# A change to a kernel

A Trainium2 kernel in raw Bass. Each change is traced through the code before it is run; then its result is given, and at the end why.

## The inputs

From the reference program:

~~~python
D_MODEL = 2048
BATCH = 1
SEQ = 256
DEPTH = 1
SGU_WIDTH = D_MODEL // 2
SGU_CHUNK = 128
SGU_GROUPS = 8
SGU_GROUP_DIM = SGU_WIDTH // SGU_GROUPS
HY_WIDTH = D_MODEL // 2
HY_ORDER = 2
HY_SHORT = 3
HY_EMB = 33
HY_BANDS = (HY_EMB - 1) // 2
HY_FILTER_HIDDEN = 64
HY_DIRS = 2
HY_DECAY_TARGET = 1e-2
HY_FAST_DECAY = 0.3
HY_SLOW_DECAY = 1.5
HY_FILTER_INIT_SCALE = 0.05
N_BRANCHES = 2
D_FF = 4 * D_MODEL
IN_WIDTH = 2 * SGU_WIDTH + (HY_ORDER + 1) * HY_WIDTH + N_BRANCHES * D_MODEL
N_MOD = 6
DEEPNORM_ALPHA = (2.0 * DEPTH) ** 0.25
DEEPNORM_BETA = (8.0 * DEPTH) ** -0.25
LN_EPS = 1e-5
DEPTH_2 = 2
N_MIXERS = 4
WIDTH = D_MODEL
EPS = 1e-6
CONV_WIDTH = 31
HG_HEAD_DIM = 128
HG_HEADS = WIDTH // HG_HEAD_DIM
HG_CHUNK = 64
DA_HEAD_DIM = 128
DA_HEADS = WIDTH // (2 * DA_HEAD_DIM)
DA_V_DIM = 2 * DA_HEAD_DIM
ROPE_THETA = 500000.0
ROPE_DIM = DA_HEAD_DIM // 4
Q_BLOCK = 128
FN_GROUPS = 8
FN_GROUP_DIM = WIDTH // FN_GROUPS
N_CONV = len(range(0, DEPTH_2, N_MIXERS))
def setup_inputs(seed=0):
    out = dict(first_inputs(seed))
    for name, value in second_inputs(seed + 1).items():
        if name != "x":
            out[name + "_2"] = value
    return out
def setup_inputs(seed=0):
    import zlib
    import numpy as np
    out = dict(_drawn_inputs(seed))
    spreads = {}
    factors = {'b_ada': 5.045,
     'b_in': 8.0,
     'sgu_ln_g': 8.0,
     'sgu_ln_b': 41.454,
     'sgu_b': 8.0,
     'hy_conv_b': 8.0,
     'hy_w1': 5.436,
     'hy_b1': 8.0,
     'hy_w2': 4.649,
     'hy_b2': 8.0,
     'hy_freq': 8.0,
     'hy_w3': 4.556,
     'b_o': 5.813,
     'b_m1': 8.0,
     'b_m2': 5.63,
     'conv_norm_2': 3.957,
     'conv_dw_b_2': 2.985,
     'conv_ln_g_2': 5.181,
     'conv_ln_b_2': 5.761,
     'hgrn_o_norm_2': 46.968,
     'hgrn_norm_2': 3.548,
     'hgrn_lb_fwd_2': 3.014,
     'hgrn_lb_bwd_2': 3.115}
    for name, (base, spread) in spreads.items():
        noise = np.random.default_rng([zlib.crc32(name.encode()), seed]).standard_normal(out[name].shape)
        drawn = base * np.exp(spread * noise) if base else spread * noise
        out[name] = __import__('jax').numpy.asarray(drawn.astype(out[name].dtype))
    for name, factor in factors.items():
        out[name] = (out[name] * factor).astype(out[name].dtype)
    return out
~~~

## The kernel

This version passes the check below. Parts that the changes do not touch are left out, as marked.

~~~python
import math
from collections import deque
from contextlib import ExitStack
import numpy as np
import concourse.bass as bass
from concourse import mybir
F32 = mybir.dt.float32
F32R = mybir.dt.float32r
U8 = mybir.dt.uint8
ACT = mybir.ActivationFunctionType
ALU = mybir.AluOpType
P = 128
T = 256
D = 2048
ALPHA = 2.0 ** 0.25
RING = 4
NSPLIT = 4
NTRIPLE = 9
NEARLY = 3
ZH, ZU, ZV, ZG = 16, 0, 8, 40
def columns():
    at, off = {}, 0
    for name, n in (("c", 16), ("b_ada", 96), ("b_in", 72), ("sgu_ln_g", 8), ("sgu_ln_b", 8),
                    ("hy_conv_w", 72), ("hy_conv_b", 24), ("hy_skip", 16), ("b_o", 16),
                    ("ln1_g", 16), ("ln1_b", 16), ("b_m1", 64), ("b_m2", 16), ("ln2_g", 16), ("ln2_b", 16),
                    ("conv_norm_2", 16), ("conv_dw_2", 31 * 16), ("conv_dw_b_2", 16), ("conv_ln_g_2", 16),
                    ("conv_ln_b_2", 16), ("hgrn_norm_2", 16), ("hgrn_lb_fwd_2", 32), ("hgrn_lb_bwd_2", 32),
                    ("hgrn_o_norm_2", 1)):
        at[name] = (off, n)
        off += n
    return at, off
COLS, NCOLS = columns()
def shape_constants():
    f = np.float32
    L = T
# ... lines 36 to 60 left out
class Program:
    def __init__(self, nc, sem):
        self.nc = nc
        self.sem = sem
        self.queue = {e: [] for e in ("PE", "ACT", "DVE", "POOL", "SP")}
        self.now = {}
        self.count = {}
        self.phase("p0")
    def phase(self, name):
        for e in ("PE", "ACT", "DVE", "POOL"):
            self.now[e] = self.sem(f"{name}_{e}")
            self.count[self.now[e].name] = 0
    def op(self, engine, fn, *waits, signal=True):
        token = None
        if signal:
            s = self.now[engine]
            self.count[s.name] += 1
            token = (s, self.count[s.name])
        self.queue[engine].append((flat(waits), fn, token and (token[0], 1)))
        return token
    def dma(self, engine, sem, out, in_, *waits):
        self.count[sem.name] = self.count.get(sem.name, 0) + 16
        token = (sem, self.count[sem.name])
        self.queue[engine].append((flat(waits), lambda e: e.dma_start(out, in_), (sem, 16)))
        return token
    def emit(self, engine, eng):
        known = {}
        for waits, fn, inc in self.queue[engine]:
            for s, v in waits:
                if known.get(s.name, 0) < v:
                    eng.wait_ge(s, v)
                    known[s.name] = v
            if fn is None:
                continue
            ins = fn(eng)
            if inc:
                ins.then_inc(*inc)
def flat(waits):
    out = []
    for w in waits:
        if w is None:
            continue
        if isinstance(w, list):
            out += flat(w)
        else:
            out.append(w)
    return out
def build(nc, d, out):
    ctx = ExitStack()
    with ctx:
        _build(nc, ctx, d, out)
def _build(nc, ctx, d, out):
    def sb(name, shape, dt=F32):
        return ctx.enter_context(nc.sbuf_tensor(name, shape, dt))
    def sem(name):
        return ctx.enter_context(nc.semaphore(name))
    pr = Program(nc, sem)
    op, dma = pr.op, pr.dma
# ... lines 119 to 121 left out
    with nc.sbuf_tensor("Ah", [P, 16, T], F32R) as Ah, nc.sbuf_tensor("Al", [P, 16, T], F32R) as Al:
        pass
    AF = sb("AF", [P, 2, 4096])
    with nc.sbuf_tensor("Bh", [P, 32, T], F32R) as Bh, nc.sbuf_tensor("Bl", [P, 32, T], F32R) as Bl:
        pass
    BF = sb("BF", [P, 64, T])
    XR = sb("XR", [P, 16, T])
    vec = sb("vec", [P, NCOLS])
    mod = sb("mod", [P, 96])
# ... lines 131 to 133 left out
    tmpA = [sb(f"tmpA{i}", [P, T]) for i in range(4)]
    misc = sb("misc", [P, 5760])
    ps = [ctx.enter_context(nc.psum_tensor(f"ps{i}", [P, 512], F32)) for i in range(8)]
    def col(name, i=0):
        o = COLS[name][0] + i
        return vec[:, o:o + 1]
# ... lines 140 to 146 left out
    KC = [k_tok, t_ones]
    order = []
    def stream(name, n, parts=(0, 1)):
        for part in parts:
            order.append((name, n, part))
# ... lines 152 to 183 left out
    arrived, slot_of, half_ready, half_free = {}, {}, {}, {}
    def load():
        while ring_free and st["dma"] < len(order):
            j = st["dma"]
            name, n, part = order[j]
            i, freed = ring_free.popleft()
            slot_of[j] = i
            arrived[j] = dma("SP", s_ring[i], ring[i][:], d[name][n][:, 8 * part:8 * part + 8, :], freed)
            st["dma"] += 1
    def split_upto(i):
        while st["split"] <= min(i, len(order) - 1):
            h = st["split"]
            load()
            if h not in arrived or (h >= NSPLIT and (h - NSPLIT) not in half_free):
                return
            src = ring[slot_of[h]][:]
            hi, lo = wh[h % NSPLIT], wl[h % NSPLIT]
            freed = half_free.get(h - NSPLIT)
            t1 = op("ACT", lambda e, hi=hi, src=src: e.copy(hi[:], src), arrived[h], freed)
            t2 = op("DVE", lambda e, hi=hi, lo=lo, src=src: e.tensor_tensor(lo[:], src, hi[:].bitcast(F32), ALU.subtract),
                    arrived[h], t1, freed)
            half_ready[h] = [t1, t2]
            ring_free.append((slot_of[h], [t1, t2]))
            st["split"] += 1
            load()
# ... lines 209 to 211 left out
    def run_later(part):
        if part == 0:
            todo = list(later)
            del later[:]
            for f in todo:
                f()
            for g in tasks:
                next(g, None)
        for g in list(ticks):
            if next(g, 0) == 0:
                ticks.remove(g)
    def flush():
        while later:
            todo = list(later)
            del later[:]
            for f in todo:
                f()
    def mm_block(dst, kind, rhs, first, last, *waits, halves_of=(0, 1), hold=None):
# ... lines 230 to 237 left out
            def tile(k, h=h, part=part, hi=hi, lo=lo, last_half=last_half):
                xh, xl, xw = rhs(8 * part + k)
                w0 = [half_ready[h], xw, list(waits)] if k == 0 else [xw]
                s0 = first and part == halves_of[0] and k == 0
                for n, (a, x) in enumerate(((hi, xh), (hi, xl), (lo, xh))):
                    t = op("PE", lambda e, a=a, x=x, s=s0 and n == 0, z=last_half and k == 7 and n == 2:
                           e.matmul(dst, a[:, k, :], x, start=s, stop=z),
                           w0 if n == 0 else [], signal=(k == 7 and n == 2))
                if k == 7:
                    half_free[h] = st["done"] = t
                return t
# ... lines 249 to 254 left out
        return tok
    def split_operand(hi, lo, src, *waits, low="POOL"):
        t1 = op("ACT", lambda e: e.copy(hi, src), *waits)
        t2 = op(low, lambda e: e.tensor_tensor(lo, src, hi.bitcast(F32), ALU.subtract), t1)
        return [t1, t2]
    main_free = [None, None, None]
    st["bank"] = 0
    def bank():
        st["bank"] = (st["bank"] + 1) % 3
        return st["bank"]
    tmp_free = [None] * 4
    st["tmp"] = 0
    def tmp():
        st["tmp"] = (st["tmp"] + 1) % 4
        return st["tmp"]
    def lagged(hi, lo, ready, low, *free):
        pend = []
        def high(i, x, t):
            pend[i][2] = op("ACT", lambda e: e.copy(hi(i), tmpA[x][:]), t, *free)
        def rest(i, x, t):
            ready[i] = tmp_free[x] = [t, op(low(i), lambda e: e.tensor_tensor(
                lo(i), tmpA[x][:], hi(i).bitcast(F32), ALU.subtract), t, *free)]
        def push(i, x, t):
            pend.append([i, x, t])
            if i >= 1:
                high(*pend[i - 1])
            if i >= 2:
                rest(*pend[i - 2])
            if i == 15:
                high(*pend[15])
                rest(*pend[14])
                rest(*pend[15])
        return push
    Ahi, Alo = lambda i: Ah[:, i, :], lambda i: Al[:, i, :]
    def Bop(ready, base=0):
        return lambda k: (Bh[:, base + k, :], Bl[:, base + k, :], ready[base + k])
    def Aop(ready):
        return lambda k: (Ah[:, k, :], Al[:, k, :], ready[k])
# ... lines 293 to 295 left out
    t_cond = op("DVE", lambda e: e.tensor_tensor(cnd[:], condx, vec[:, COLS["c"][0]:COLS["c"][0] + 16], ALU.mult), t)
# ... lines 297 to 302 left out
    def ada_load():
        j = ada["at"]
        if j >= 192:
            return
        i = j % len(ada_slots)
        ada_here[j] = dma("SP", s_ada[i], ada_slots[i], d["w_ada"][j // 2].rearrange("p a b -> p (a b)")[
            :, 1024 * (j % 2):1024 * (j % 2) + 1024], ada_free[i])
        ada["at"] += 1
    def ada_add(acc):
        j = ada["n"]
        w = ada_slots[j % len(ada_slots)]
        k = j % 16
        if k == 0:
            t = op("DVE", lambda e: e.tensor_scalar(acc, w, cnd[:, 0:1], None, ALU.mult), ada_here[j],
                   t_cond, ada["read"].get(id(acc)))
        else:
            t = op("DVE", lambda e: e.scalar_tensor_tensor(acc, w, cnd[:, k:k + 1], acc, ALU.mult, ALU.add),
                   ada_here[j], ada["last"][id(acc)])
        ada["last"][id(acc)] = ada_free[j % len(ada_slots)] = t
        ada["n"] += 1
        if k == 15:
            g = j // 16
            def reduce():
                bk = bank()
                for c in range(8):
                    tp = op("PE", lambda e, c=c: e.matmul(ps[bk][:, c:c + 1], acc[:, c * P:c * P + P], ones[:, 0, 0:1],
                                                          start=True, stop=True), t, main_free[bk], KC, signal=c == 7)
                ada["read"][id(acc)] = tp
                o = COLS["b_ada"][0] + 8 * g
                main_free[bk] = ada["mod"] = op("DVE", lambda e: e.tensor_tensor(
                    mod[:, 8 * g:8 * g + 8], ps[bk][:, 0:8], vec[:, o:o + 8], ALU.add), tp, KC)
            later.append(reduce)
    def ada_next(acc, upto):
        if ada["n"] < upto:
            ada_load()
            ada_add(acc)
# ... lines 339 to 352 left out
    def filter_loads(names):
        for name in names:
            dst = {"k_dft": dft, "k_feats": feats, "hy_w1": w1, "hy_w2": w2, "hy_b": hb, "hy_w3": w3,
                   "k_window": win}[name]
            fw[name] = dma("SP", s_f[name], dst, d[name], t_cond if name == "k_dft" else None)
    kscr = nc.dram_tensor("kscr", [2, 4, P, 1024], F32, kind="Internal").ap()
    TWO_PI = 2.0 * math.pi
# ... lines 360 to 362 left out
    MAGIC = 12582912.0
    def sine_layer(dst, pre, bcol, *waits):
        t = op("DVE", lambda e: e.tensor_scalar(ha, pre, hb[:, bcol:bcol + 1], hb[:, 2:3], ALU.add, ALU.mult), *waits)
        rel = t
        t = op("DVE", lambda e: e.tensor_scalar(hn, ha, 1.0 / TWO_PI, MAGIC, ALU.mult, ALU.add), t)
        t = op("DVE", lambda e: e.tensor_scalar(hn, hn, MAGIC, None, ALU.subtract), t)
        for c in (C1, C2, C3):
            t = op("DVE", lambda e, c=c: e.scalar_tensor_tensor(ha, hn, -c, ha, ALU.mult, ALU.add), t)
        t = op("DVE", lambda e: e.tensor_scalar(ha, ha, 3.1415925, -3.1415925, ALU.min, ALU.max), t)
        return op("ACT", lambda e: e.activation(dst, ha, ACT.Sin), t), rel
    def filters():
# ... lines 374 to 381 left out
        t2, rel = sine_layer(h2, ps[4][0:64, 0:256], 1, t)
# ... lines 383 to 385 left out
        done = []
        pend = []
        i = 0
        def windowed():
            t, tt, n, b, u = pend.pop(0)
            free[u] = op("DVE", lambda e: e.tensor_tensor(
                hw[:, tt, n * 512:n * 512 + 512], ps[b][:], win[:, tt, (n % 2) * 512:(n % 2) * 512 + 512],
                ALU.mult), t, fw["k_window"])
            done.append(free[u])
# ... lines 395 to 410 left out
        for c in range(4):
            for tt in range(2):
                f = hw[:, tt, c * 512:c * 512 + 512]
                g = hw[:, tt, 2048 + c * 512:2048 + c * 512 + 512]
                tm = tms[(2 * c + tt) % 4]
                ta = op("DVE", lambda e, f=f, g=g, tm=tm: e.tensor_tensor(tm, f, g, ALU.subtract), done[-1],
                        over[-4:-3])
                tb = op("POOL", lambda e, f=f, g=g: e.tensor_tensor(f, f, g, ALU.add), ta)
                tc = op("ACT", lambda e, g=g, tm=tm: e.copy(g, tm), tb)
                hsd[c // 2] += [tb, tc]
# ... lines 421 to 426 left out
        for o in range(2):
            for q in range(4):
                u = (4 * o + q) % 2
                parts = []
                for ri in range(2):
                    b = 3 + i % 3
                    for m in range(2):
                        for tt in range(2):
                            src = hw[:, tt, ri * 2048 + o * 1024 + q * 256:ri * 2048 + o * 1024 + q * 256 + 256]
                            t = op("PE", lambda e, b=b, m=m, tt=tt, ri=ri, src=src: e.matmul(
                                ps[b][:, m * 256:m * 256 + 256], dft[:, 2 * ri + tt, m * P:m * P + P], src,
                                start=tt == 0, stop=tt == 1), [hsd[o], free[i % 3], fw["k_dft"]] if m + tt == 0 else [],
                                signal=(m + tt == 2))
                    free[i % 3] = op("ACT", lambda e, b=b, u=u, ri=ri: e.copy(
                        ksb[:, u, ri * 512:ri * 512 + 512], ps[b][:]), t, kfree[u], done[-1])
                    parts.append(free[i % 3])
                    i += 1
                    yield
                kfree[u] = dma("POOL", s_scr[u], kscr[o, q], ksb[:, u, :], parts)
        filters.done = [kfree[0], kfree[1], free]
        filters.stored = kfree[1]
    accs = [AF[:, 0, 1024 * i:1024 * i + 1024] for i in range(2)]
    s_x = sem("s_x")
    filter_loads(("k_feats", "hy_w1", "hy_w2", "hy_b"))
    fg = None
    for j in range(7):
        ada_load()
    for j in range(64):
        if ada["at"] < 64:
            ada_load()
        if j == 1:
            filter_loads(("hy_w3",))
        if j == 3:
            filter_loads(("k_window",))
        if j == 12:
            filter_loads(("k_dft",))
            t_mask = dma("SP", sem("s_mask"), maskf, d["k_masks"])
        if j == 30:
            t_mask = op("DVE", lambda e: e.tensor_copy(masks[:], maskf), t_mask)
        if j == 40:
            t_x = dma("SP", s_x, XR[:].rearrange("p a b -> p (a b)"), d["x"])
        ada_add(accs[(j // 16) % 2])
        if j == 1:
            fg = filters()
        if fg:
            next(fg, None)
        if j == 52:
            load()
        if j == 58:
            split_upto(NSPLIT - 1)
        if j % 16 == 3:
            flush()
    flush()
    for _ in fg:
        pass
    ada_slots[:], ada_free[:], s_ada[:] = ada_slots[6:], ada_free[6:], s_ada[6:]
    t_mod1 = op("DVE", lambda e: e.tensor_scalar(mod[:, 16:32], mod[:, 16:32], 1.0, None, ALU.add), ada["mod"])
    acc1 = XR[:, 4:8, :].rearrange("p a b -> p (a b)")
    acc2 = misc[:, 2048:3072]
    pr.phase("p1")
    split_upto(NSPLIT - 1)
    ada_load()
    h_ready = {}
    push = lagged(Ahi, Alo, h_ready, lambda i: "POOL" if i % 3 == 1 else "DVE")
    for k in range(16):
        i = tmp()
        if k % 4 == 3:
            t = op("ACT", lambda e, k=k, i=i: e.activation(tmpA[i][:], XR[:, k, :], ACT.Identity, bias=mod[:, k:k + 1],
                                                           scale=mod[:, 16 + k:17 + k]), t_x, t_mod1, tmp_free[i])
        else:
            t = op("DVE", lambda e, k=k, i=i: e.tensor_scalar(tmpA[i][:], XR[:, k, :], mod[:, 16 + k:17 + k],
                                                              mod[:, k:k + 1], ALU.mult, ALU.add), t_x, t_mod1,
                   tmp_free[i])
        push(k, i, t)
    zh = lambda i: BF[:, i, :]
    uu = lambda i: BF[:, 24 + i, :]
    vv = lambda i: BF[:, 32 + i, :]
    gate = lambda i: BF[:, 40 + i, :] if i < 24 else XR[:, i - 16, :]
    pad = [misc[:, 2048 + 260 * i:2048 + 260 * i + 258] for i in range(2)]
    padz = [op("DVE", lambda e, i=i, c=c: e.memset(pad[i][:, c:c + 1], 0.0), t_mask) for i in range(2) for c in (0, 257)]
    pad_free = [None, None]
    zh_ready, u_ready, v_ready, g_ready = {}, {}, {}, {}
    BI = lambda n: col("b_in", n)
    filt_free = filters.done
    def conv_chain(i, src, taps, dst, bias_ap, *waits):
        w = [col("hy_conv_w", 24 * j + i) for j in range(3)]
        t = op("DVE", lambda e: e.tensor_scalar(dst, src[:, 0:256], w[0], bias_ap, ALU.mult, ALU.add), *waits)
        for j in (1, 2):
            t = op("DVE", lambda e, j=j: e.scalar_tensor_tensor(dst, src[:, j:j + 256], w[j], dst, ALU.mult, ALU.add), t)
        return t
    ut = misc[:, 2600:3112].rearrange("p (a c) -> p a c", a=2)
    yr = misc[:, 3112:3624]
    yi = misc[:, 3624:4136]
    t1b = misc[:, 4136:4648]
    khat = XR[:, 0:4, :].rearrange("p a b -> p (a b)")
    s_k = sem("s_k")
    t_h_all = [h_ready[i] for i in range(16)]
    def hyena():
        k_free = t_h_all
        ut_free = yr_free = None
        bfree = {4: None, 5: None, 6: None, 7: None}
        for o in range(2):
            for q in range(4):
                tk = dma("POOL", s_k, khat, kscr[o, q], filters.stored, filters.done, k_free, t_h_all)
                for tt in range(2):
                    for c in range(2):
                        t = op("PE", lambda e, tt=tt, c=c, q=q: e.transpose(
                            ps[4][:, tt * 256 + c * P:tt * 256 + c * P + P], zh(2 * q + c)[:, tt * P:tt * P + P],
                            ident[:]), [zh_ready[2 * q], zh_ready[2 * q + 1], bfree[4], KC], signal=tt + c == 2)
                bfree[4] = t_ut = op("ACT", lambda e: e.copy(ut.rearrange("p a c -> p (a c)"), ps[4][:]), t, ut_free)
                yield
                toks = []
                for ri in range(2):
                    for m in range(2):
                        for tt in range(2):
                            t = op("PE", lambda e, ri=ri, m=m, tt=tt: e.matmul(
                                ps[5 + ri][:, m * 256:m * 256 + 256], dft[:, 2 * ri + tt, m * P:m * P + P],
                                ut[:, tt, :], start=tt == 0, stop=tt == 1), [t_ut, bfree[5 + ri], fw["k_dft"]],
                                signal=m + tt == 2)
                    toks.append(t)
                ut_free = toks[-1]
                kr, ki = khat[:, 0:512], khat[:, 512:1024]
                a = op("DVE", lambda e: e.tensor_tensor(yr, ps[5][:], kr, ALU.mult), toks[0], tk, yr_free)
                b = op("DVE", lambda e: e.tensor_tensor(t1b, ps[6][:], ki, ALU.mult), toks[1])
                a = op("DVE", lambda e: e.tensor_tensor(yr, yr, t1b, ALU.subtract), a, b)
                c = op("DVE", lambda e: e.tensor_tensor(yi, ps[5][:], ki, ALU.mult), a)
                bfree[5] = c
                b = op("DVE", lambda e: e.tensor_tensor(t1b, ps[6][:], kr, ALU.mult), a)
                bfree[6] = b
                k_free = b
                c = op("DVE", lambda e: e.tensor_tensor(yi, yi, t1b, ALU.add), c, b)
# ... lines 558 to 570 left out
                    t2 = op("DVE", lambda e, i=i, ch=ch, x=x, o=o: e.scalar_tensor_tensor(
                        tmpA[x][:], zh(i), col("hy_skip", 8 * o + i), ps[7][:, ch * 256:ch * 256 + 256],
                        ALU.mult, ALU.add), t, tmp_free[x])
                    bfree[7] = t2
                    t3 = op("DVE", lambda e, i=i, x=x, o=o: e.tensor_tensor(zh(i), tmpA[x][:], zh(8 * (o + 1) + i),
                                                                          ALU.mult), t2, zh_ready[8 * (o + 1) + i])
# ... lines 577 to 579 left out
        hyena.bfree = bfree
    def ln_mean(i, n, row, tile, bankap, ready, free, out):
        out["mean"] = op("PE", lambda e: e.matmul(bankap, ones[:, row, :], tile, start=i == 0, stop=i == n - 1),
                         ready, KC, free)
    sm = sb("sm", [P, 16])
    t_eps = [op("DVE", lambda e, j=j, v=v: e.memset(sm[:, j:j + 1], v)) for j, v in enumerate((1e-5, 1e-6))]
    def square_sums(bk, i, n, row, sq, *waits):
        return op("PE", lambda e: e.matmul(ps[bk][:, 0:256], ones[:, row, :], sq, start=i == 0, stop=i == n - 1), *waits)
    def rsqrt_rows(bk, scale, eps, dst, *waits):
        eps = sm[:, 0:1] if eps == 1e-5 else sm[:, 1:2]
        t = op("ACT", lambda e: e.activation(dst, ps[bk][:, 0:256], ACT.Sqrt, scale=scale, bias=eps), t_eps, *waits)
        yield
        rsqrt_rows.done = op("DVE", lambda e: e.reciprocal(dst, dst), t)
    def layer_norm(group, tiles, n, gs, row, eps, sq, stat, mean, vb, t_mean, ready, var_free, after):
        sqf = [None, None]
        subs = []
        for g in range(n // gs):
            ap = group(g)
            sa = sq[g % 2]
            bc = mean.unsqueeze(1).to_broadcast([P, gs, T])
            ts = op("DVE", lambda e, ap=ap, bc=bc: e.tensor_tensor(ap, ap, bc, ALU.subtract), t_mean,
                    [ready[i] for i in range(g * gs, g * gs + gs)])
            subs.append(ts)
            tq = op("ACT", lambda e, ap=ap, sa=sa: e.activation(sa.rearrange("p (a b) -> p a b", a=gs), ap, ACT.Square),
                    ts, sqf[g % 2])
            for i in range(gs):
                t = square_sums(vb, g * gs + i, n, row, sa[:, i * T:i * T + T], tq, var_free)
            sqf[g % 2] = t
            if (g * gs) % 4 == 0:
                yield
        layer_norm.mean_free = subs[-1]
        yield from rsqrt_rows(vb, 1.0, eps, stat, t, subs)
        layer_norm.var_free = t = rsqrt_rows.done
        for i in range(n):
            t2 = op("DVE", lambda e, i=i: e.tensor_tensor(tiles(i), tiles(i), stat, ALU.mult), t, subs[i // gs], sqf)
            after(i, t2)
            if i % 4 == 3:
                yield
        layer_norm.stat_free = t2
# ... lines 619 to 624 left out
    vstat = {}
    def sgu():
        vn = {}
        def after(i, t):
            vn[i] = op("DVE", lambda e: e.tensor_scalar(vv(i), vv(i), col("sgu_ln_g", i), col("sgu_ln_b", i),
                                                        ALU.mult, ALU.add), t)
# ... lines 631 to 654 left out
                t3 = op("DVE", lambda e, x=x, g=g: e.tensor_tensor(
                    tmpA[x][:].rearrange("p (a b) -> p a b", a=2),
                    ps[3][:, 256:512].rearrange("p (a b) -> p a b", a=2),
                    bsb[g % 2].unsqueeze(1).to_broadcast([P, 2, P]), ALU.add), t2, tb, tmp_free[x])
                bf = t_add[g] = t3
                u_ready[g] = tmp_free[x] = op("DVE", lambda e, x=x, g=g: e.tensor_tensor(
                    uu(g), uu(g), tmpA[x][:], ALU.mult), t3, u_ready[g])
                yield
        sgu.done = bf
    ada["read"][id(acc1)] = t_h_all
    for i, n in enumerate(n_in):
# ... lines 666 to 690 left out
        if i == 40:
            tasks.append(sgu())
        ada_next(acc1, 144)
    t_in_done = st["done"]
    for g in tasks:
        for _ in g:
# ... lines 697 to 701 left out
    bo, bm2, l1g, l1b = (COLS[n][0] for n in ("b_o", "b_m2", "ln1_g", "ln1_b"))
    t_gb1 = op("DVE", lambda e: e.tensor_tensor(gb[:, 0:16], mod[:, 32:48], vec[:, bo:bo + 16], ALU.mult), ada["mod"])
    pr.phase("p2")
    ab = {}
    ab_hi = {}
    for k in range(17):
# ... lines 708 to 710 left out
        if k >= 1:
            src, w, t1 = ab_hi[k - 1]
            ab[k - 1] = [t1, op("DVE" if k % 3 else "POOL", lambda e, k=k - 1, src=src: e.tensor_tensor(
                Al[:, k, :], src, Ah[:, k, :].bitcast(F32), ALU.subtract), t1, w, t_in_done)]
    ab_all = [ab[k] for k in range(16)]
    ada["read"][id(acc2)] = [ab_all, sgu.done, hyena.bfree[7]]
    m_ready = {}
    for n in range(16):
        bk = bank()
        ya, yb = ps[bk][:, 0:256], ps[bk][:, 256:512]
        mm_block(ya, "w_ab", Aop(ab), True, True, main_free[bk], halves_of=(0,))
        t = mm_block(yb, "w_ab", Aop(ab), True, True, halves_of=(1,))
        x, y = tmp(), tmp()
        t1 = op("DVE", lambda e, x=x, ya=ya, n=n: e.tensor_tensor(tmpA[x][:], ya, gate(n), ALU.mult), t, g_ready[n],
                tmp_free[x])
        t2 = op("DVE", lambda e, y=y, yb=yb, n=n: e.tensor_tensor(tmpA[y][:], yb, gate(16 + n), ALU.mult),
                g_ready[16 + n], tmp_free[y])
        main_free[bk] = t2
        t3 = op("DVE", lambda e, x=x, y=y: e.tensor_tensor(tmpA[x][:], tmpA[x][:], tmpA[y][:], ALU.add), t1, t2)
        tmp_free[y] = t3
        m_ready[n] = tmp_free[x] = split_operand(Bh[:, n, :], Bl[:, n, :], tmpA[x][:], t3, ab_all)
        ada_next(acc1 if ada["n"] < 144 else acc2, 160)
    flush()
    t_x = dma("POOL", sem("s_x2"), XR[:].rearrange("p a b -> p (a b)"), d["x"], t2, sgu.done, hyena.bfree[7],
              ada["read"][id(acc1)])
    xr_ready = {}
    def residual(kind, rhs, n, blocks, scale, bias, alpha, *waits):
        bk = bank()
        dst = ps[bk][:, 0:256]
        for i in range(blocks):
            t = mm_block(dst, kind, rhs[i], i == 0, i == blocks - 1, main_free[bk])
        x = tmp()
        if bias is None:
            t = op("ACT", lambda e: e.activation(tmpA[x][:], dst, ACT.Identity, scale=scale), t, tmp_free[x], list(waits[1:]))
        else:
            t = op("ACT", lambda e: e.activation(tmpA[x][:], dst, ACT.Identity, scale=scale, bias=bias), t,
                   tmp_free[x], list(waits[1:]))
        main_free[bk] = t
        t = op("DVE", lambda e: e.scalar_tensor_tensor(XR[:, n, :], XR[:, n, :], alpha, tmpA[x][:], ALU.mult, ALU.add),
               t, waits[0])
        tmp_free[x] = xr_ready[n] = t
    lnst = {}
    mean_ap = ps[7][:, 0:256]
    xg = lambda g: XR[:, 4 * g:4 * g + 4, :]
    xt = lambda i: XR[:, i, :]
    lsq = [misc[:, 1024 * i:1024 * i + 1024] for i in range(2)]
    rstd = statb[:, 0:256]
    def mean_later(n, free, tile=xt, ready=xr_ready):
        later.append(lambda: ln_mean(n, 16, 2, tile(n), mean_ap, ready[n], free, lnst))
    for n in range(16):
        residual("w_o", [Bop(m_ready)], n, 1, mod[:, 32 + n:33 + n], gb[:, n:n + 1], ALPHA, t_x, t_gb1)
        mean_later(n, hyena.bfree[7])
        ada_next(acc2, 160)
    flush()
    t = op("DVE", lambda e: e.tensor_scalar(mod[:, 64:80], mod[:, 64:80], 1.0, None, ALU.add), ada["mod"])
    t_gp = op("DVE", lambda e: e.tensor_tensor(gp[:, 0:16], vec[:, l1g:l1g + 16], mod[:, 64:80], ALU.mult), t)
    t = op("DVE", lambda e: e.tensor_tensor(gp[:, 16:32], vec[:, l1b:l1b + 16], mod[:, 64:80], ALU.mult), t)
    t_gp = [t_gp, op("DVE", lambda e: e.tensor_tensor(gp[:, 16:32], gp[:, 16:32], mod[:, 48:64], ALU.add), t)]
    t_wo_done = st["done"]
    a_ready = {}
    push1 = lagged(Ahi, Alo, a_ready, lambda i: "POOL" if i % 3 == 1 else "DVE", t_wo_done)
    def after1(i, t):
        x = tmp()
        if i % 2:
            t1 = op("DVE", lambda e: e.tensor_scalar(tmpA[x][:], XR[:, i, :], gp[:, i:i + 1], gp[:, 16 + i:17 + i],
                                                     ALU.mult, ALU.add), t, t_gp, tmp_free[x])
        else:
            t1 = op("ACT", lambda e: e.activation(tmpA[x][:], XR[:, i, :], ACT.Identity, scale=gp[:, i:i + 1],
                                                  bias=gp[:, 16 + i:17 + i]), t, t_gp, tmp_free[x])
        xr_ready[i] = t1
        push1(i, x, t1)
# ... lines 782 to 784 left out
    def late_gain():
        for i in range(16):
            xr_ready[i] = op("POOL", lambda e, i=i: e.tensor_scalar(XR[:, i, :], XR[:, i, :], col("ln1_g", i),
                                                                    col("ln1_b", i), ALU.mult, ALU.add), xr_ready[i])
            yield
    pr.phase("p4")
    tasks.append(late_gain())
    b_free = t_wo_done
    for half in range(2):
        r_ready = {}
        for n in range(32):
            bk = bank()
            dst = ps[bk][:, 0:256]
            t = mm_block(dst, "w_m1", Aop(a_ready), True, True, main_free[bk])
            x = tmp()
            t = op("ACT", lambda e, x=x, dst=dst, n=n, half=half: e.activation(
                tmpA[x][:], dst, ACT.Relu, bias=col("b_m1", 32 * half + n)), t, tmp_free[x])
            main_free[bk] = t
            t = op("DVE", lambda e, x=x: e.tensor_tensor(tmpA[x][:], tmpA[x][:], tmpA[x][:], ALU.mult), t)
            r_ready[n] = tmp_free[x] = split_operand(Bh[:, n, :], Bl[:, n, :], tmpA[x][:], t, b_free)
            ada_next(acc2, 192)
        flush()
        if half == 0:
            del tasks[:]
            for i in range(2):
                ring_free.append((RING + i, ada_free[i]))
            t_gb2 = op("DVE", lambda e: e.tensor_tensor(gb[:, 16:32], mod[:, 80:96], vec[:, bm2:bm2 + 16], ALU.mult),
                       ada["mod"])
        for n in range(16):
            rhs = [Bop(r_ready, 0), Bop(r_ready, 16)]
            residual("w_m2", rhs, n, 2, mod[:, 80 + n:81 + n], gb[:, 16 + n:17 + n] if half == 0 else None,
                     ALPHA if half == 0 else 1.0, xr_ready[n], t_gb2)
            if half:
                mean_later(n, layer_norm.mean_free)
        b_free = st["done"]
    flush()
    def square(i, ready, free):
        k = i % 2
        tq = op("ACT", lambda e: e.activation(lsq[0][:, k * T:k * T + T], XR[:, i, :], ACT.Square), ready,
                square.free[k])
        square.free[k] = lnst["mean"] = square_sums(7, i, 16, 2, lsq[0][:, k * T:k * T + T], tq, free)
    square.free = [None, None]
    def rms(gain, ready, a_free):
        for _ in rsqrt_rows(7, 1.0, 1e-6, rstd, lnst["mean"], layer_norm.stat_free):
            pass
        t = rms.bank_free = rsqrt_rows.done
        made = {}
        push = lagged(Ahi, Alo, made, lambda i: "POOL" if i % 3 == 1 else "DVE", a_free)
        for i in range(16):
            x = tmp()
            t2 = op("DVE", lambda e, i=i, x=x: e.scalar_tensor_tensor(tmpA[x][:], XR[:, i, :], col(gain, i),
                                                                    rstd, ALU.mult, ALU.mult), t,
                    tmp_free[x], ready[i])
            push(i, x, t2)
        return made
    def after2(i, t):
        xr_ready[i] = op("ACT", lambda e: e.activation(XR[:, i, :], XR[:, i, :], ACT.Identity, scale=col("ln2_g", i),
                                                       bias=col("ln2_b", i)), t)
        square(i, xr_ready[i], layer_norm.mean_free)
    for _ in layer_norm(xg, xt, 16, 4, 2, 1e-5, lsq, rstd, mean_ap, 6, lnst["mean"], xr_ready,
                        layer_norm.var_free, after2):
        pass
    pr.phase("p6")
    a_ready = rms("conv_norm_2", xr_ready, b_free)
    cpad = [misc[:, 2048 + 288 * i:2048 + 288 * i + 286] for i in range(2)]
    cacc = [misc[:, 2624 + 256 * i:2880 + 256 * i] for i in range(2)]
    pacc = [misc[:, 3136 + 256 * i:3392 + 256 * i] for i in range(2)]
    NTMP = 6
    ptmp = [misc[:, 3648 + 256 * i:3904 + 256 * i] for i in range(NTMP)]
    pt_free = [None] * NTMP
    st["pt"] = 0
    NPOOL = 14
    cz = [op("DVE", lambda e, i=i, c=c: e.memset(cpad[i][:, c:c + 15], 0.0), xr_ready[15]) for i in range(2)
          for c in (0, 271)]
    cz += [rms.bank_free]
    cp_free = [None, None]
    y_ready, sz_ready = {}, {}
    def taps(n, tv):
        cp, ca, pa, o = cpad[n % 2], cacc[n % 2], pacc[n % 2], BF[:, n, :]
        tap = lambda j: col("conv_dw_2", 16 * j + n)
        free = cp_free[n % 2]
        nd = 31 - NPOOL
        acc = {}
        tp = None
        steps = 6
        for step in range(steps):
            for j in range(nd + NPOOL * step // steps, nd + NPOOL * (step + 1) // steps):
                y, w = pa, [tv, free]
                if tp is not None:
                    st["pt"] = (st["pt"] + 1) % NTMP
                    y, w = ptmp[st["pt"]], [tv, pt_free[st["pt"]]]
                t1 = op("ACT", lambda e, y=y, j=j: e.activation(y, cp[:, j:j + 256], ACT.Copy, scale=tap(j)), w)
                if tp is None:
                    tp = t1
                else:
                    tp = pt_free[st["pt"]] = op("POOL", lambda e, y=y: e.tensor_tensor(pa, pa, y, ALU.add), t1, tp)
            for j in range(nd * step // steps, nd * (step + 1) // steps):
                if j == 0:
                    acc[0] = op("DVE", lambda e: e.tensor_scalar(o, cp[:, 0:256], tap(0), col("conv_dw_b_2", n),
                                                                 ALU.mult, ALU.add), tv, b_free)
                elif j == 1:
                    acc[1] = op("DVE", lambda e: e.tensor_scalar(ca, cp[:, 1:257], tap(1), None, ALU.mult), tv, free)
                else:
                    a = ca if j % 2 else o
                    acc[j % 2] = op("DVE", lambda e, a=a, j=j: e.scalar_tensor_tensor(
                        a, cp[:, j:j + 256], tap(j), a, ALU.mult, ALU.add), acc[j % 2])
            if step == steps - 1:
                ta = op("DVE", lambda e: e.tensor_tensor(o, o, ca, ALU.add), acc[0], acc[1])
                y_ready[n] = cp_free[n % 2] = op("POOL", lambda e: e.tensor_tensor(o, o, pa, ALU.add), ta, tp)
            yield
        yield
        yield
        ln_mean(n, 16, 2, o, mean_ap, y_ready[n], rms.bank_free, lnst)
    c_ready = {}
    def conv_norm():
        for _ in range(4):
            yield
        yield from layer_norm(lambda g: BF[:, 4 * g:4 * g + 4, :], lambda i: BF[:, i, :], 16, 4, 2, 1e-6, lsq,
                              rstd, mean_ap, 6, lnst["mean"], y_ready, layer_norm.var_free,
                              c_ready.__setitem__)
    for n in n_cv:
        bk = bank()
        dst = ps[bk][:, 0:256]
        t = mm_block(dst, "conv_w_in_2", Aop(a_ready), True, True, main_free[bk])
        if 16 <= n < 32:
            xb = tmp()
            t_sig = op("ACT", lambda e, xb=xb, dst=dst: e.activation(tmpA[xb][:], dst, ACT.Sigmoid), t, tmp_free[xb])
            main_free[bk] = t_sig
        elif n < 16:
            t = op("DVE", lambda e, cp=cpad[n % 2], dst=dst, xb=xb: e.tensor_tensor(cp[:, 15:271], dst, tmpA[xb][:],
                                                                                  ALU.mult),
                   t, t_sig, cp_free[n % 2], cz)
            main_free[bk] = tmp_free[xb] = t
            ticks.append(taps(n, t))
        else:
            xs = tmp()
            t = op("ACT", lambda e, xs=xs, dst=dst: e.activation(tmpA[xs][:], dst, ACT.Sigmoid), t, tmp_free[xs])
            main_free[bk] = tmp_free[xs] = sz_ready[n - 32] = op("DVE", lambda e, n=n, xs=xs, dst=dst: e.tensor_tensor(
                BF[:, n - 16, :], tmpA[xs][:], dst, ALU.mult), t, b_free)
            if n == 32 + NTRIPLE + 1:
                ticks.append(conv_norm())
    for g in ticks:
        for _ in g:
            pass
    del ticks[:]
    t_cv_done = st["done"]
    y_norm = c_ready
    c_ready = {}
    push = lagged(lambda i: Bl[:, i, :], lambda i: Bl[:, 16 + i, :], c_ready, lambda i: "POOL" if i % 3 == 1 else "DVE",
                  b_free)
    made = {}
    for i in range(18):
        if i < 16:
            x = tmp()
            made[i] = x, op("ACT", lambda e, i=i, x=x: e.activation(
                tmpA[x][:], BF[:, i, :], ACT.Silu, scale=col("conv_ln_g_2", i), bias=col("conv_ln_b_2", i)), y_norm[i],
                tmp_free[x])
        if 1 <= i <= 16:
            x, t = made[i - 1]
            t = op("DVE", lambda e, i=i - 1, x=x: e.tensor_tensor(tmpA[x][:], tmpA[x][:], BF[:, 16 + i, :], ALU.mult), t,
                   sz_ready[i - 1])
            push(i - 1, x, t)
    def add_to_x(n, dst, t):
        return op("DVE", lambda e: e.tensor_tensor(XR[:, n, :], XR[:, n, :], dst, ALU.add), t, xr_ready[n])
    def add_residual(kind, rhs, n):
        bk = bank()
        dst = ps[bk][:, 0:256]
        t = mm_block(dst, kind, rhs, True, True, main_free[bk])
        main_free[bk] = xr_ready[n] = add_to_x(n, dst, t)
    a_ready = {}
    push8 = lagged(Ahi, Alo, a_ready, lambda i: "DVE", t_cv_done)
    def next_operand(n):
        square(n, xr_ready[n], [layer_norm.mean_free, layer_norm.var_free])
        x = tmp()
        push8(n, x, op("ACT", lambda e: e.activation(tmpA[x][:], XR[:, n, :], ACT.Copy, scale=col("hgrn_norm_2", n)),
                       xr_ready[n], tmp_free[x]))
    for n in range(16):
        add_residual("conv_w_out_2", lambda k: (Bl[:, k, :], Bl[:, 16 + k, :], c_ready[k]), n)
        later.append(lambda n=n: next_operand(n))
    flush()
    t_co_done = st["done"]
    pr.phase("p8")
    for _ in rsqrt_rows(7, 1.0, 1e-6, rstd, lnst["mean"], layer_norm.stat_free):
        pass
    t_rms = rsqrt_rows.done
    lbt = misc[:, 512:640]
    t_lb = []
    for k, name in enumerate(("hgrn_lb_fwd_2", "hgrn_lb_bwd_2")):
        o = COLS[name][0]
        dif = misc[:, 640 + 16 * k:656 + 16 * k]
        t = op("DVE", lambda e, o=o, dif=dif: e.tensor_tensor(dif, vec[:, o + 16:o + 32], vec[:, o:o + 16],
                                                              ALU.subtract), t_co_done)
        for s, sign in enumerate((1.0, -1.0)):
            t_lb.append(op("ACT", lambda e, k=k, s=s, sign=sign, dif=dif: e.activation(
                lbt[:, 32 * k + 16 * s:32 * k + 16 * s + 16], dif, ACT.Sigmoid, scale=sign), t))
    one_row = misc[:, 768:1024]
    t_one = op("DVE", lambda e: e.memset(one_row, 1.0), t_co_done)
# ... lines 982 to 999 left out
    def head(hd, r):
# ... lines 1001 to 1003 left out
        E = [slot(u, 6, 2), slot(u, 8, 2)]
        Kp = [slot(u, 10 + i) for i in range(3)]
        Qp = [slot(u, 13 + i) for i in range(3)]
        A = slot(u, 4, 2).rearrange("p (a s t) -> p a s t", a=2, s=2)
        V = slot(u, 3)
        e_free = [None, free["E", u]]
        kq_free = [free["q", u]] * 3
        diff, made, score, done = {}, {}, {}, []
# ... lines 1012 to 1023 left out
                    ts.append(op("DVE", lambda e, a0=a0, a1=a1, k=k, s=s: e.tensor_tensor(
                        Ev[:, k, :, s, :], a0, a1, ALU.subtract), r["e0"], r["e1"], e_free[v]))
# ... lines 1026 to 1029 left out
                t = op("POOL", lambda e: e.tensor_tensor(Kp[w], kk[0], kk[1], ALU.add), r["k0"], r["k1"], kq_free[w])
# ... lines 1031 to 1037 left out
                tq.append(op("POOL", lambda e, dst=split(dst, h), src=split(src, h), k=k, s=s: e.tensor_tensor(
                    dst[:, :, s, :], src[:, :, s, :], Ev[:, k, :, s, :], ALU.mult), t, r["q"], r["k0"], r["k1"],
                    kq_free[w]))
            e_free[v] = free["E", u] = tq
            made[li] = Kp[w], Qp[w], tq
        def scores(li):
            h, b = halvings[li], 4 + li % 3
            Ku, Qu, tq = made[li]
            for s in range(2):
                x = 1 - s if h == 128 else s
                t = op("PE", lambda e, s=s, x=x, Ku=Ku, Qu=Qu: e.matmul(
                    ps[b][:, s * P:s * P + P], Ku[:, s * P:s * P + P], Qu[:, x * P:x * P + P], start=True, stop=True),
                    tq, bank_last[b])
            score[li] = kq_free[li % 3] = free["q", u] = t
        def place(li):
            h, b = halvings[li], 4 + li % 3
            if h == 128:
                t = op("ACT", lambda e: e.copy(slot(u, 5), ps[b][:, 0:256]), score[li], free["o", u])
            else:
                mk = masks[:, li - 1, :].unsqueeze(1).to_broadcast([P, 2, P])
                pv = ps[b][:, 0:256].rearrange("p (s t) -> p s t", s=2)
                t = op("DVE", lambda e: e.copy_predicated(A[:, 0, :, :], mk, pv), score[li], t_mask, done)
            done.append(t)
            bank_last[b] = t
# ... lines 1062 to 1064 left out
            r[f"e{k}"] = e_free[0] = op("DVE", lambda e, k=k: e.tensor_tensor_scan(
                ecum[u][k][:, 1:257], one_row, slot(u, 6 + k), 0.0, ALU.mult, ALU.add), t_ln, t_one, t_e0,
                free["e", u])
        LAG = 4
# ... lines 1069 to 1171 left out
    def _(eng):
        pr.emit("SP", eng)
    @block.gpsimd
    def _(eng):
        pr.emit("POOL", eng)
    @block.scalar
    def _(eng):
        pr.emit("ACT", eng)
    @block.vector
    def _(eng):
        pr.emit("DVE", eng)
    @block.tensor
    def _(eng):
        pr.emit("PE", eng)
_BLOCKS = ("w_in", "w_o", "w_m1", "w_m2", "conv_w_in_2", "conv_w_out_2", "hgrn_w_in_2", "hgrn_w_out_2")
def _blocks(w):
    k, n = w.shape
    return np.ascontiguousarray(w.reshape(k // D, 16, P, n // P, P).transpose(3, 0, 2, 1, 4)).reshape(-1, P, 16, P)
# ... lines 1190 to 1208 left out
def kernel(**inputs):
    import concourse.bacc as _bacc
    from concourse.bass_utils import run_bass_kernel_spmd as _run
    arrays = _layout(inputs)
    nc = _bacc.Bacc("TRN2", target_bir_lowering=False, num_devices=1)
    d = {n: nc.dram_tensor("in_" + n, v.shape, mybir.dt.from_np(v.dtype), kind="ExternalInput").ap()
         for n, v in arrays.items()}
    out = nc.dram_tensor("out_0", (P, 16, T), F32, kind="ExternalOutput").ap()
    build(nc, d, out)
    r = _run(nc, [{"in_" + n: v for n, v in arrays.items()}], core_ids=[0])
    got = r.results[0]["out_0"]
    return np.ascontiguousarray(got.transpose(2, 1, 0)).reshape(1, T, D)
~~~

## The check

Each version is built for the chip and then run in the instruction-level simulator with its race detector on. The run must end, and the outputs must be finite and agree with the reference within bounds. A version can fail by a data race, a semaphore race, a deadlock, NaN or inf, wrong values, a read of memory that it has not written, or a refusal by the build. The simulator fills memory that was never written with NaN and refuses most reads of bytes that still belong to an earlier tile.

## Change 1, to the kernel above

~~~diff
--- before.py
+++ after.py
@@ -446,7 +446,7 @@
         filters.done = [kfree[0], kfree[1], free]
         filters.stored = kfree[1]
     accs = [AF[:, 0, 1024 * i:1024 * i + 1024] for i in range(2)]
-    s_x = sem("s_x")
+    s_x = [sem(f"s_x{i}") for i in range(4)]
     filter_loads(("k_feats", "hy_w1", "hy_w2", "hy_b"))
     fg = None
     for j in range(7):
@@ -463,17 +463,15 @@
             t_mask = dma("SP", sem("s_mask"), maskf, d["k_masks"])
         if j == 30:
             t_mask = op("DVE", lambda e: e.tensor_copy(masks[:], maskf), t_mask)
-        if j == 40:
-            t_x = dma("SP", s_x, XR[:].rearrange("p a b -> p (a b)"), d["x"])
+        if j == 57:
+            t_x = [dma("SP", s_x[i], XR[:, 4 * i:4 * i + 4, :].rearrange("p a b -> p (a b)"),
+                       d["x"][:, 1024 * i:1024 * i + 1024]) for i in range(4)]
+            load()
         ada_add(accs[(j // 16) % 2])
         if j == 1:
             fg = filters()
         if fg:
             next(fg, None)
-        if j == 52:
-            load()
-        if j == 58:
-            split_upto(NSPLIT - 1)
         if j % 16 == 3:
             flush()
     flush()
@@ -484,7 +482,6 @@
     acc1 = XR[:, 4:8, :].rearrange("p a b -> p (a b)")
     acc2 = misc[:, 2048:3072]
     pr.phase("p1")
-    split_upto(NSPLIT - 1)
     ada_load()
     h_ready = {}
     push = lagged(Ahi, Alo, h_ready, lambda i: "POOL" if i % 3 == 1 else "DVE")
@@ -492,12 +489,14 @@
         i = tmp()
         if k % 4 == 3:
             t = op("ACT", lambda e, k=k, i=i: e.activation(tmpA[i][:], XR[:, k, :], ACT.Identity, bias=mod[:, k:k + 1],
-                                                           scale=mod[:, 16 + k:17 + k]), t_x, t_mod1, tmp_free[i])
+                                                           scale=mod[:, 16 + k:17 + k]), t_x[k // 4], t_mod1, tmp_free[i])
         else:
             t = op("DVE", lambda e, k=k, i=i: e.tensor_scalar(tmpA[i][:], XR[:, k, :], mod[:, 16 + k:17 + k],
-                                                              mod[:, k:k + 1], ALU.mult, ALU.add), t_x, t_mod1,
+                                                              mod[:, k:k + 1], ALU.mult, ALU.add), t_x[k // 4], t_mod1,
                    tmp_free[i])
         push(k, i, t)
+        if k in (3, 6):
+            split_upto(0 if k == 3 else 1)
     zh = lambda i: BF[:, i, :]
     uu = lambda i: BF[:, 24 + i, :]
     vv = lambda i: BF[:, 32 + i, :]
@@ -731,7 +730,7 @@
         m_ready[n] = tmp_free[x] = split_operand(Bh[:, n, :], Bl[:, n, :], tmpA[x][:], t3, ab_all)
         ada_next(acc1 if ada["n"] < 144 else acc2, 160)
     flush()
-    t_x = dma("POOL", sem("s_x2"), XR[:].rearrange("p a b -> p (a b)"), d["x"], t2, sgu.done, hyena.bfree[7],
+    t_x = dma("POOL", sem("s_xagain"), XR[:].rearrange("p a b -> p (a b)"), d["x"], t2, sgu.done, hyena.bfree[7],
               ada["read"][id(acc1)])
     xr_ready = {}
     def residual(kind, rhs, n, blocks, scale, bias, alpha, *waits):
@@ -837,10 +836,20 @@
                     tmp_free[x], ready[i])
             push(i, x, t2)
         return made
+    pair_free = [None, None]
     def after2(i, t):
-        xr_ready[i] = op("ACT", lambda e: e.activation(XR[:, i, :], XR[:, i, :], ACT.Identity, scale=col("ln2_g", i),
-                                                       bias=col("ln2_b", i)), t)
-        square(i, xr_ready[i], layer_norm.mean_free)
+        if i % 2:
+            xr_ready[i] = op("DVE", lambda e: e.tensor_scalar(XR[:, i, :], XR[:, i, :], col("ln2_g", i), col("ln2_b", i),
+                                                              ALU.mult, ALU.add), t)
+            sq = lsq[0][:, i // 2 % 2 * 512:i // 2 % 2 * 512 + 512]
+            tq = op("ACT", lambda e: e.activation(sq.rearrange("p (a b) -> p a b", a=2), XR[:, i - 1:i + 1, :],
+                                                  ACT.Square), xr_ready[i - 1], xr_ready[i], pair_free[i // 2 % 2])
+            for k in range(2):
+                lnst["mean"] = pair_free[i // 2 % 2] = square_sums(7, i - 1 + k, 16, 2, sq[:, k * T:k * T + T], tq,
+                                                                   layer_norm.mean_free)
+        else:
+            xr_ready[i] = op("ACT", lambda e: e.activation(XR[:, i, :], XR[:, i, :], ACT.Identity, scale=col("ln2_g", i),
+                                                           bias=col("ln2_b", i)), t)
     for _ in layer_norm(xg, xt, 16, 4, 2, 1e-5, lsq, rstd, mean_ap, 6, lnst["mean"], xr_ready,
                         layer_norm.var_free, after2):
         pass
@@ -896,12 +905,27 @@
         yield
         ln_mean(n, 16, 2, o, mean_ap, y_ready[n], rms.bank_free, lnst)
     c_ready = {}
+    push7 = lagged(lambda i: Bl[:, i, :], lambda i: Bl[:, 16 + i, :], c_ready, lambda i: "POOL" if i % 3 == 1 else "DVE",
+                   b_free)
+    silu = {}
+    def gate_z(i):
+        x, t = silu[i]
+        push7(i, x, op("DVE", lambda e: e.tensor_tensor(tmpA[x][:], tmpA[x][:], BF[:, 16 + i, :], ALU.mult), t,
+                       sz_ready[i]))
+    def gated(i, t):
+        x = tmp()
+        silu[i] = x, op("ACT", lambda e: e.activation(tmpA[x][:], BF[:, i, :], ACT.Silu, scale=col("conv_ln_g_2", i),
+                                                      bias=col("conv_ln_b_2", i)), t, tmp_free[x])
+        if i:
+            gate_z(i - 1)
+        if i == 15:
+            gate_z(15)
     def conv_norm():
         for _ in range(4):
             yield
         yield from layer_norm(lambda g: BF[:, 4 * g:4 * g + 4, :], lambda i: BF[:, i, :], 16, 4, 2, 1e-6, lsq,
                               rstd, mean_ap, 6, lnst["mean"], y_ready, layer_norm.var_free,
-                              c_ready.__setitem__)
+                              gated)
     for n in n_cv:
         bk = bank()
         dst = ps[bk][:, 0:256]
@@ -928,22 +952,6 @@
             pass
     del ticks[:]
     t_cv_done = st["done"]
-    y_norm = c_ready
-    c_ready = {}
-    push = lagged(lambda i: Bl[:, i, :], lambda i: Bl[:, 16 + i, :], c_ready, lambda i: "POOL" if i % 3 == 1 else "DVE",
-                  b_free)
-    made = {}
-    for i in range(18):
-        if i < 16:
-            x = tmp()
-            made[i] = x, op("ACT", lambda e, i=i, x=x: e.activation(
-                tmpA[x][:], BF[:, i, :], ACT.Silu, scale=col("conv_ln_g_2", i), bias=col("conv_ln_b_2", i)), y_norm[i],
-                tmp_free[x])
-        if 1 <= i <= 16:
-            x, t = made[i - 1]
-            t = op("DVE", lambda e, i=i - 1, x=x: e.tensor_tensor(tmpA[x][:], tmpA[x][:], BF[:, 16 + i, :], ALU.mult), t,
-                   sz_ready[i - 1])
-            push(i - 1, x, t)
     def add_to_x(n, dst, t):
         return op("DVE", lambda e: e.tensor_tensor(XR[:, n, :], XR[:, n, :], dst, ALU.add), t, xr_ready[n])
     def add_residual(kind, rhs, n):
~~~

### Trace

1. Hunks in order.
 - `s_x` becomes four semaphores `s_x0..s_x3`.
 - The x load moves from j=40 to j=57, in four 1024-column pieces. `load()` moves from j=52 to j=57, and both early `split_upto(NSPLIT - 1)` calls go.
 - The p1 loop waits on `t_x[k // 4]` and splits half 0 after k=3 and half 1 after k=6.
 - `"s_x2"` becomes `"s_xagain"`.
 - `after2` squares pairs into `lsq[0]`, 512 columns per pair, and sums them in bank 7. Odd tiles get their gain on DVE.
 - The silu, gate and split of the conv output move into `gated`, the `after` callback of `conv_norm`. It uses `tmpA`, `tmp_free` and Bl. The standalone 18-trip loop goes.

2. x load. Does each piece cover the tiles that wait on it? Piece 0 is `XR[:, 0:4]` with columns 0..1023, and k=0..3 wait on `t_x[0]`. k=6 waits on piece 1 (tiles 4..7), and k=15 on piece 3 (12..15). Each token is a tuple, which `flat` appends. The second x load has its own name, so `s_x2` belongs only to piece 2. The DMA carries no wait, but it stands later in the SP queue than before, behind more `ada_free` waits. At j=56 `ada["at"]` reaches 64 (7 before the loop, 57 within it), so no w_ada load of this loop comes after it. XR is written later than before, so earlier users of those bytes have only more time.

3. Splits. Halves 0..3 have no predecessor in `half_free`, so `freed` is None. Half 0 is arrived because `load()` ran at j=57. Both split ops wait on `arrived[h]`, and DVE waits on the ACT copy. Halves 2 and 3 must come from a call inside `mm_block`. Those lines (230 to 237) are left out. `half_ready[h]` is looked up when the tile is built, and later halves have no other visible caller, so that call has to exist. Nothing printed gives a fault here.

4. `after2`, first pair: i=0 gives an ACT gain. i=1 gives a DVE gain, then the square of `XR[:, 0:2, :]` into `lsq[0]` columns 0..511, waiting on both `xr_ready` tokens. Both shapes are [P, 2, 256]. The sums have indices 0 and 1, so start is at index 0. Middle pair, i=7: columns 512..1023, indices 6 and 7, waiting on `pair_free[1]` from i=3. Last, i=15: indices 14 and 15, so stop is at 15. Do these writes overrun squares still read by the variance sums? Each gain waits on t2, and t2 waits on `sqf`, the last PE reads of both square buffers.

5. `square.free` is now [None, None] when `next_operand` first runs. Could `square(0)` overwrite `lsq[0]` while PE reads it? It waits on `xr_ready[0]`, which follows a conv_w_out matmul queued on PE after every earlier square sum. The Trainium skill's tensor engine page states that matmuls complete in program order, so those reads are done.

6. `cz` now waits on a DVE token for `xr_ready[15]`. It still follows t2(15), and `cpad` starts at column 2048 of misc, past `lsq`. No overlap appears.

7. Is Bl free while the conv matmuls still run? Their moving operand is Ah/Al. y sits in BF tiles 0..15 and the gates in 16..31. Bh takes 32 tiles and Bl the other 32 of BF's 64, by the declarations. `push7` waits on `b_free`, the last reader of Bl. `sz_ready[i]` must exist when `gate_z(i)` is built. The first gates built are the low ones, and index 15 is built in the drain after the loop.

8. `tmpA` rotation in `gated`, taken alone. `lagged` sets `tmp_free[x]` only in `rest`, and `push(i)` runs `rest(i - 2)`. `gated(i)` calls `gate_z(i - 1)`, so `gated(i)` ends with `rest(i - 3)`. With slots a, a+1, a+2, a+3 for i=0..3, `gated(3)` releases a, and `gated(4)` takes a. That is exactly enough with four slots and no other caller of `tmp()`. The question is whether another caller comes between.

9. When does the callback run? `conv_norm` is appended at n = 32 + 9 + 1 = 42. `run_later(part)` takes a part argument and advances every tick, so it appears to be called once per half, two ticks per block. The calling lines are left out, but the passing code supports two. `taps` gives `ln_mean` on its ninth call, and `conv_norm` evaluates `lnst["mean"]` on its fifth. If taps(15) starts with block 41, its calls 1..4 fall in blocks 41 and 42, and its ninth in 45. `conv_norm` starts with 43, and its fifth call is in 45, on the same tick, after taps in list order.

10. Going on with that count: calls 5, 6, 7, 8 are the four groups, two each in blocks 45 and 46. Block 47 holds call 9 (Sqrt) and call 10. Call 10 issues the reciprocal and t2 for i=0..3, hence `gated(0..3)`, and stops at `if i % 4 == 3: yield`. Slots a..a+3 are taken and only a is released. Tiles 1, 2 and 3 are pending.

11. The main loop then reaches `xs = tmp()` for n=47 and takes slot a. Its wait is on `tmp_free[a]` from `rest(0)`, which is sound in itself. The drain `for g in ticks` resumes with `gated(4)`, whose `tmp()` gives a+1. Tile 1 still needs that slot. `tmp_free[a+1]` is a token from before `gated(1)`.

12. Order of the ops then built: ACT `Silu` of tile 4 writes `tmpA[a+1]`, waiting on t2(4) and the stale token. DVE gate of tile 3. ACT high(2). Then `rest(1)`, on POOL since 1 % 3 == 1, reads `tmpA[a+1]` and waits only on high(1). ACT queued high(1) before the silu. Does anything order the POOL read before the silu's write? t2(4) is a DVE normalise that waits on `t`, `subs` and `sqf`, none of them from POOL. No wait joins the two.

13. The offset remains: `gated(5)` takes a+2 before `rest(2)` is queued. DVE runs t2(5), the gate of tile 4, then `rest(2)`, while silu(5) waits only on t2(5). That is again a read and a write with no order, and so on to the end. In the removed loop no other `tmp()` stood between the trips, so the four-slot spacing of step 8 held.

14. Weighing: the semaphores, the x pieces and the paired squares close. The `tmpA` reuse does not. It rests on a tick landing before a main-loop `tmp()`, which the alignment in step 9 supports. The lost spacing could also give a wrong low part, but the race detector should meet the unordered pair first, at `tmpA[a+1]` between ACT's silu of tile 4 and POOL's subtraction for tile 1. The forecast is a data race.

Verdict before the run: it fails with a data race (chance of passing: 10 in 100).

### Result

The version failed with a data race.

~~~text
RaceCondition: Single-core race (core 0)
WRITE(tmpA1) without proper synchronization with prior op READ(tmpA1) which is Pool instruction #387, but this WRITE is only synchronized with Pool instructions through #386.
Prior Instruction I-3663 :  PL TensorTensor wait:S[p6_ACT]>=379 out=[dt.float32r@Bl_set+4352:[[8192, 128], [1, 256]]] in=[dt.float32@tmpA1_set:[[256, 128], [1, 256]], dt.float32@Bl_set+256:[[8192, 128], [1, 256]]] op=AluOpType.subtract  update:S[p6_POOL]++1
Current Instruction I-7599 : ACT Activation wait:S[p6_DVE]>=462 out=[dt.float32@tmpA1_set:[[256, 128], [1, 256]]] in=[dt.float32@BF_set+1024:[[16384, 128], [1, 256]], dt.float32@vec_set+1020:[[1113, 128], [1, 1]], dt.float32@vec_set+1004:[[1113, 128], [1, 1]], 0] func=ActivationFunctionType.Silu  update:S[p6_ACT]++1
~~~

## Trying a fix

Steps 8 to 12 found this fault. The message's slot is `tmpA1`: `Bl_set+256` and `Bl_set+4352` are tiles 1 and 17 of Bl, so Pool's subtraction is `rest(1)`, and `BF_set+1024` is tile 4, step 12's silu. A repair can keep `gated` on its own slot spacing across the main loop's `tmp()`.

~~~diff
--- before.py
+++ after.py
@@ -914,4 +914,6 @@
                        sz_ready[i]))
     def gated(i, t):
+        if i > 3:
+            st["tmp"] = silu[i - 4][0] - 1
         x = tmp()
         silu[i] = x, op("ACT", lambda e: e.activation(tmpA[x][:], BF[:, i, :], ACT.Silu, scale=col("conv_ln_g_2", i),
~~~

From tile 4 on, `tmp()` returns the slot of tile i - 4, whose `rest` is already queued and stored in `tmp_free`. One main-loop call between groups takes just that free slot and leaves its own token there, so tile 4 waits on it. Two such calls between groups would break this, but ticks likely run twice per block. The waits follow build order, so no cycle appears. A later hidden fault in the moved code is the remaining risk. Chance of passing: 87 in 100.

The patched version passed the check.

The run confirms that the race is gone, with simulated results within bounds; the patched version was not run on a chip. The patch cures the fault and keeps every part of the change. Tile 4's silu waits for block 47's product in the same slot. That ticks run twice per block was a guess at left-out lines. `after1` also picks with `tmp()` in a callback, but its driver is left out.

## Why change 1 failed

The rule comes from the message and the code: a write must be ordered after every earlier read of its bytes, and a token fetched before the reader is built cannot do that. Before the change, the standalone loop built all its picks in one run, so from tile 4 on each pick found the release token of the tile four before it. The Trainium skill's architecture overview says that engines run in parallel and synchronize only through semaphores, so a chip could overwrite tile 1 before the subtraction.

The trace in hindsight. The cause is right; steps 8 to 12 decided it.

Step 13, "and so on to the end", is false. The extra pick shifts the ring once: tiles 4, 5 and 6 take slots whose `rest` is not yet built. Tile 7 takes the slot of block 47, and tile 8 takes tile 4's slot after `gated(7)` built `rest(4)`.

Step 12, "waits only on high(1)", is false: `rest` also waits on `*free`, here `b_free`. Step 13, "silu(5) waits only on t2(5)", is false in the same way: it also waits on the stale `tmp_free[x]`. Neither extra wait orders the pair.

Step 9 rested on the left-out calls of `run_later` and on block order; the first result supports it. Step 3 rested on left-out lines of `mm_block`; the patched version passes with those splits, the x pieces and the paired squares kept.

To carry over. When work moves from its own loop into a generator ticked by another loop, count the picks from a shared rotating buffer between each pick and the building of its release token, including picks made while the generator is paused.
